# A change to a kernel

A Trainium2 kernel in raw Bass. Each change is traced through the code before it is run; then its result is given, and at the end why.

## The inputs

From the reference program:

~~~python
D_MODEL = 1024
BATCH = 1
SEQ = 256
DEPTH = 2
MLA_HEADS = 6
MLA_Q_RANK = 384
MLA_KV_RANK = 256
MLA_NOPE = 64
MLA_ROPE = 32
MLA_QK = MLA_NOPE + MLA_ROPE
MLA_V = 64
DIFF_HEADS = 4
DIFF_QK = 64
DIFF_V = 2 * DIFF_QK
GQA_HEADS = 6
GQA_KV_HEADS = 2
GQA_GROUP = GQA_HEADS // GQA_KV_HEADS
GQA_DIM = 64
GRID_W = 64
Q_BLOCK = 128
ROPE_THETA = 10000.0
EPS = 1e-6
FFN_HIDDEN = -(-(8 * D_MODEL) // (3 * 256)) * 256
IN_SIZES = [
    MLA_Q_RANK, MLA_KV_RANK, MLA_ROPE,
    DIFF_HEADS * 2 * DIFF_QK, DIFF_HEADS * 2 * DIFF_QK, DIFF_HEADS * DIFF_V,
    GQA_HEADS * GQA_DIM, GQA_KV_HEADS * GQA_DIM, GQA_KV_HEADS * GQA_DIM,
]
IN_WIDTH = sum(IN_SIZES)
IN_OFFSETS = [int(v) for v in np.cumsum(IN_SIZES)[:-1]]
MIX_WIDTH = MLA_HEADS * MLA_V + DIFF_HEADS * DIFF_V + GQA_HEADS * GQA_DIM
HEAD_DIM = 64
NA_HEADS = 8
NA_WIDTH = NA_HEADS * HEAD_DIM
NA_KH_MAX = 8
NA_KW = 16
NA_QCOLS = 16
NA_KCOLS = NA_QCOLS + NA_KW
SW_HEADS = 8
SW_KV_HEADS = 2
SW_WINDOW = 128
def setup_inputs(seed=0):
    out = dict(first_inputs(seed))
    for name, value in second_inputs(seed + 1).items():
        if name != "x":
            out[name + "_2"] = value
    return out
def setup_inputs(seed=0):
    import zlib
    import numpy as np
    out = dict(_drawn_inputs(seed))
    spreads = {}
    factors = {'mla_q_norm': 8.0,
     'mla_kv_norm': 8.0,
     'mla_q_gain': 8.0,
     'mla_k_gain': 8.0,
     'diff_q_gain': 4.109,
     'diff_k_gain': 3.832,
     'diff_out_gain': 4.325,
     'gqa_q_gain': 8.0,
     'gqa_k_gain': 8.0,
     'ffn_norm': 3.022,
     'emb_ln_g_2': 7.748,
     'emb_ln_b_2': 7.743,
     'b_gate_2': 34.288,
     'na_rpb_2': 8.0,
     'sw_sink_2': 64.0}
    for name, (base, spread) in spreads.items():
        noise = np.random.default_rng([zlib.crc32(name.encode()), seed]).standard_normal(out[name].shape)
        drawn = base * np.exp(spread * noise) if base else spread * noise
        out[name] = __import__('jax').numpy.asarray(drawn.astype(out[name].dtype))
    for name, factor in factors.items():
        out[name] = (out[name] * factor).astype(out[name].dtype)
    return out
~~~

## The kernel

This version passes the check below. Parts that the changes do not touch are left out, as marked.

~~~python
import math
from contextlib import ExitStack
import numpy as np
import concourse.bass as bass
from concourse import mybir
F32 = mybir.dt.float32
F32R = mybir.dt.float32r
I32 = mybir.dt.int32
U32 = mybir.dt.uint32
ALU = mybir.AluOpType
ACT = mybir.ActivationFunctionType
AX = mybir.AxisListType
P = 128
S = 256
TB = S // P
D = 1024
KD = D // P
# ... lines 18 to 50 left out
NE = 8
FFE = 3584
# ... lines 53 to 55 left out
RAW = 8
SPLIT = 4
AHEAD = SPLIT - 1
PERIOD = RAW
FC = 256
# ... lines 61 to 70 left out
H_FF1 = FF1 // FC * 6
H_L1 = H_IN1 + H_UQ + H_UKV + H_O + H_FF1
H_MIX2 = sum(halves_of(w) for _, w in chunks_in2()) + 2 * (W_NA // P) + D // P
H_EXP = FFE // FC * 6
# ... lines 75 to 78 left out
H_DENSE = LAYERS * H_L1 + 2 * H_MIX2 + H_FF1
MOE_AT = H_DENSE
TOTAL = MOE_AT + NE * H_EXP
assert 2 * H_EXP % PERIOD == 0 and MOE_AT % 2 == 0 and TOTAL % 2 == 0
# ... lines 83 to 86 left out
def stream_order():
# ... lines 88 to 98 left out
    for x in range(1, NE):
        a = MOE_AT + x * H_EXP
# ... lines 101 to 126 left out
E_HH = E_SIL + TB * FC
E_S = E_HH + TB * FC
# ... lines 129 to 146 left out
class Count:
# ... lines 148 to 151 left out
    def enter(self, i, per):
        self.saved.append((self.base, self.n, per))
        self.base = self.base + (i * per + self.n)
        self.n = 0
    def leave(self, trips):
        base, n, per = self.saved.pop()
        assert self.n == per, (self.n, per)
        self.base, self.n = base, n + trips * per
# ... lines 160 to 162 left out
class Stream:
    def __init__(self):
        self.s, self.periods = 0, 0
    def half(self, d=0):
        s = self.s + d
        return s, self.periods
    def done(self, d=0):
        return self.periods * PERIOD + (self.s + d + 1)
def build(nc, A):
    ctx = ExitStack()
    with ctx:
# ... lines 174 to 180 left out
        X = sb("X", [P, TB, D])
# ... lines 182 to 192 left out
        ident = sb("ident", [P, P])
        colg = sb("colg", [P, LAYERS, CGW])
        bcol = sb("bcol", [P, N_GATE])
        rw = sb("rw", [P, KD, 2 * NE], F32R)
        flag = sb("flag", [P, 8], I32)
        idx = sb("idx", [P, TB, 8], U32)
        bank = [ctx.enter_context(nc.psum_tensor(f"bank{i}", [P, 512], F32)) for i in range(8)]
# ... lines 200 to 211 left out
        HH = arena[:, E_HH:E_S].rearrange("p (t n) -> p t n", t=TB)
        SE = arena[:, E_S:E_S + TB * P].rearrange("p (t n) -> p t n", t=TB)
# ... lines 214 to 226 left out
        hT_hi, hT_lo = x_hi[:, KD:KD + 2, :], x_lo[:, KD:KD + 2, :]
# ... lines 228 to 242 left out
        CW, POS = sm(2 * XW), sm(2 * XW)
        MSK = sm(16)
        oh0, oh1, tmp8 = sm(16), sm(16), sm(16)
        cntm = sm(8)
# ... lines 247 to 252 left out
        tri, ones = tab[:, 2 * D:2 * D + P], tab[:, 2 * D + P:2 * D + 2 * P]
        router = sb("router", [P, KD, NE])
# ... lines 255 to 266 left out
        route_in = sem("route_in")
# ... lines 268 to 318 left out
        route = sem("route")
        pos_full = sem("pos_full")
        plan_done = sem("plan_done")
        se_ready = sem("se_ready")
        xe_full = sem("xe_full")
        xe_hi = sem("xe_hi")
        xe_lo = sem("xe_lo")
# ... lines 326 to 329 left out
        def split_hi(e, st, d):
            s, n = st.half(d)
            slot = s % RAW
            e.wait_ge(raw_in[slot], (n + (s // PERIOD + 1)) * 16)
# ... lines 334 to 340 left out
        def lo_ready(s, n=0):
            if s in POOL_LO:
                return lo_pool, POOL_BEFORE[s] + 1
            return lo_done, n * PERIOD + (s + 1 - POOL_BEFORE[min(s, TOTAL)])
        class Eng:
            def __init__(self, e, kind):
# ... lines 347 to 358 left out
                self.ff = Count()
                self.ln = Count()
                self.chain = Count()
            def link(self, ins):
                ins.then_inc(dve_step, 1)
                self.chain.n += 1
                self.e.wait_ge(dve_step, self.chain.at())
# ... lines 366 to 386 left out
        def tp_stage(E, src, blocks, k0, gain=None, parts=1, banks=(4, 5, 6, 7), between=None):
            e = E.e
            E.pairs = (blocks + 1) // 2
            for b0 in range(0, blocks, 2):
# ... lines 391 to 394 left out
                if E.kind == "pe":
                    wait(e, tp_lo, E.tp.at(1 - len(banks)))
                    for b in range(nb):
                        for tb in range(TB):
                            i = e.transpose(pb[:, b * S + tb * P:b * S + (tb + 1) * P],
                                            src[:, tb, (b0 + b) * P:(b0 + b + 1) * P], ident[:, :])
# ... lines 401 to 434 left out
        def need_rs(E, n=None):
            E.e.wait_ge(rs_ready, E.rs.at() if n is None else n)
        def square_sums(E):
            if E.kind == "act":
                for tb in range(TB):
                    i = nc.scalar.activation(junk[:, tb, :], X[:, tb, :], ACT.Square, accum_out=ssx[:, tb:tb + 1])
                i.then_inc(sq_done, 1)
        def row_scale(E, eps):
            if E.kind == "pool":
                e = E.e
                e.wait_ge(sq_done, E.xr.at(1))
                e.tensor_scalar(msx, ssx, 1.0 / D, eps, ALU.mult, ALU.add).then_inc(msx_done, 1)
# ... lines 447 to 451 left out
        def norm_transposes(E, gain, banks, first=False):
            tp_stage(E, X, KD, 0, gain, parts=2, banks=banks, between=E.prologue if first else None)
            square_sums(E)
            row_scale(E, EPS)
        def gemm_cols(E, width, evac_act, evac_dve, fresh=False, aside=None, kn=KD, b=None):
# ... lines 457 to 465 left out
            for hx in range(nh):
                if fresh:
# ... lines 468 to 488 left out
        def gemm_rows(E, nh, k0, b0=0):
# ... lines 490 to 501 left out
        def scalar_rows(E, fn, b0=0):
# ... lines 503 to 522 left out
        def sums(E, at, n, d, y):
            E.link(E.e.tensor_reduce(ms[:, at:at + TB * n], y.rearrange("p (m d) -> p m d", d=d), AX.X, ALU.add))
        def mean(E, at, n, d, whole):
            a, b = (1.0, EPS * d) if whole else (1.0 / d, EPS)
            return E.e.tensor_scalar(ms[:, at:at + n], ms[:, at:at + n], a, b, ALU.mult, ALU.add)
# ... lines 528 to 540 left out
        def unit(E, bk, dst, srcs, w=P, scale=1.0, gains=None, lag=1):
# ... lines 542 to 546 left out
            if E.kind == "pe":
                wait(e, qk_lo, E.qk.at(1 - lag))
                for b, src in enumerate(srcs):
                    for tb in range(TB):
                        i = e.transpose(pb[:, b * S + tb * P:b * S + (tb + 1) * P], src(tb), ident[:, :])
# ... lines 552 to 572 left out
        def attention(E, maps, aside, act_copies=False, units=None, lag=1):
# ... lines 574 to 591 left out
            for step in range(M + lag + 1):
# ... lines 593 to 596 left out
                if m < M:
# ... lines 598 to 611 left out
                    if E.kind == "dve":
                        e.wait_ge(s_full, g + 1)
                        if "bias" in a:
                            a["bias_wait"](E)
                            wait(e, p_ready, g + 1 - 2)
                            for tb in range(TB):
                                i = e.tensor_tensor_reduce(SS[:, m % 2, tb, :], sbk[:, tb * S:(tb + 1) * S],
                                                           a["bias"][:, tb, :], 1.0, -3.0e38, ALU.add, ALU.max,
# ... lines 620 to 623 left out
                        else:
                            E.link(e.tensor_reduce(mx[:, sc2], sbk[:, :].rearrange("p (t n) -> p t n", t=TB),
                                                   AX.X, ALU.max))
# ... lines 627 to 645 left out
                if 0 <= m < M:
                    g = E.map.at(m)
                    tbk = bank[2]
                    if E.kind == "pe":
# ... lines 650 to 653 left out
                        for kb in range(TB):
                            for tb in range(TB):
                                i = e.transpose(tbk[:, kb * S + tb * P:kb * S + (tb + 1) * P],
                                                PP[:, m % 2, tb, kb * P:(kb + 1) * P], ident[:, :])
# ... lines 658 to 661 left out
                if 0 <= m < M:
# ... lines 663 to 678 left out
                    if E.kind == "dve":
                        if "sink" in a:
                            E.link(e.tensor_tensor(psum_[:, sc2], psum_[:, sc2], esink[:, sc2], ALU.add))
# ... lines 682 to 687 left out
                        if a.get("minus"):
                            tt = t3[:, 0:TB * w].rearrange("p (t n) -> p t n", t=TB)
                            E.link(e.tensor_tensor(tt, src, r, ALU.mult))
                            i = e.tensor_tensor(a["out"], a["out"], tt, ALU.add)
# ... lines 692 to 704 left out
        def add_to_x(E, alpha, banks):
            e = E.e
            if E.kind == "dve":
                for c in range(2):
                    for tb in range(TB):
                        x = X[:, tb, c * 512:(c + 1) * 512]
                        i = e.scalar_tensor_tensor(x, x, alpha, banks[2 * tb + c][:, :], ALU.mult, ALU.add)
# ... lines 712 to 717 left out
        def first_layer(E, l):
# ... lines 719 to 741 left out
            def rotate(part, c, f, at):
# ... lines 743 to 754 left out
                if part == 1 and c == C_DQ:
                    rows_made["diff"] = E.rs.at()
                    if E.kind == "dve":
                        E.link(crossed(E, x, 8, f, [(0, DQ)], z, 0))
                        E.link(e.tensor_tensor(x, x, over_heads(CT[:, :, f:f + DQ], 8), ALU.mult))
                        e.tensor_tensor(x, x, z, ALU.add).then_inc(qk_src, 1)
                    E.qks.n += 1
                if part == 1 and c == C_DK and E.kind == "dve":
                    E.link(turned(E, x, 8, f, [(0, DQ)], heads_view(t1, 8, 64), z, 0))
                    E.link(e.tensor_tensor(t1, t1, t2, ALU.add))
# ... lines 765 to 769 left out
            def latent_squares(part):
# ... lines 771 to 784 left out
                if part == 1:
                    if E.kind == "dve":
                        e.wait_ge(hs_done, E.hs.at())
                        e.tensor_scalar(ms[:, at_l:at_l + 4], ms[:, at_l:at_l + 4], 1.0, EPS, ALU.mult,
                                        ALU.add).then_inc(ms_ready, 1)
                    rsqrt(E, at_l, 4)
                    rows_made["latent"] = E.rs.at()
            def latent_blocks(which):
# ... lines 793 to 796 left out
                places = [(pair_of(b_cq), 0, 2), (pair_of(b_cq + 2, 1), 2, 1),
                          ((x_hi[:, KD:KD + nk, :], x_lo[:, KD:KD + nk, :]), nq, nk)]
                dst, j, n = places[which]
# ... lines 800 to 808 left out
            def gain_column():
                if E.kind == "pe":
                    e.wait_ge(tab_in, (l + 1) * 48)
                    e.wait_ge(qk_lo, E.qk.at())
                    e.transpose(bank[0][:, 0:P], rowv[:, R_OG:R_OG + DV], ident[:, :]).then_inc(og_full, 1)
# ... lines 814 to 816 left out
            def chunk(j, aside, b=None):
# ... lines 818 to 826 left out
                gemm_cols(E, n, scale_act, scale_dve, fresh=c == 0, aside=aside, b=b)
# ... lines 828 to 883 left out
            def tables(part):
# ... lines 885 to 889 left out
                if E.kind == "dve" and part == 2:
                    for j in range(2):
                        a = R_LAM + 2 * j * DQ
                        i = e.tensor_tensor_reduce(t1[:, 0:DQ], rowv[:, a:a + DQ], rowv[:, a + DQ:a + 2 * DQ], 1.0, 0.0,
                                                   ALU.mult, ALU.add, lamv[:, j:j + 1])
# ... lines 895 to 899 left out
                if E.kind == "dve" and part == 3:
                    e.wait_ge(lam_exp, l + 1)
                    E.link(e.tensor_tensor(nlam[:, :], lame[:, 1:2], lame[:, 0:1], ALU.subtract))
                    E.link(e.tensor_scalar(nlam[:, :], nlam[:, :], -lambda_init, None, ALU.add))
# ... lines 904 to 923 left out
            def latent_heads(step):
# ... lines 925 to 936 left out
                if step == 1:
                    if E.kind == "dve":
# ... lines 939 to 941 left out
                        for tb in range(TB):
                            E.link(e.tensor_tensor_reduce(z[:, 0:MROPE], kr[:, tb, 0], kr[:, tb, 0], 1.0, 0.0,
                                                          ALU.mult, ALU.add, ssk[:, tb:tb + 1]))
                        m = ms[:, at_mk:at_mk + nq_].rearrange("p (t h) -> p t h", t=TB)
                        E.link(e.tensor_tensor(m, m, ssk.unsqueeze(2).to_broadcast([P, TB, MH]), ALU.add))
# ... lines 947 to 951 left out
                if step == 2 and E.kind == "dve":
# ... lines 953 to 955 left out
                    E.link(e.tensor_tensor(q4[:, :, :, MNOPE:MQK], q4[:, :, :, MNOPE:MQK], zq, ALU.add))
                if step == 3 and E.kind == "dve":
# ... lines 958 to 962 left out
                    E.link(e.tensor_tensor(kr1, kr1, kr2, ALU.add))
# ... lines 964 to 975 left out
            def grouped(part, c, h, f, at):
# ... lines 977 to 989 left out
                if part == 1 and c == C_GQ:
                    rows_made["gqa"] = E.rs.at()
                    if E.kind == "dve":
                        E.link(crossed(E, x, h, f, turns, z, 0))
                        E.link(e.tensor_tensor(x, x, over_heads(CT[:, :, f:f + GD], h), ALU.mult))
                        e.tensor_tensor(x, x, z, ALU.add).then_inc(qk_src, 1)
                        drain_dve(E)
                    E.qks.n += 1
                if part == 1 and c == C_GK and E.kind == "dve":
                    E.link(turned(E, x, h, f, turns, heads_view(y, h, GD), z, 0))
                    E.link(e.tensor_tensor(heads_view(y, h, GD), heads_view(y, h, GD), z, ALU.add))
# ... lines 1001 to 1166 left out
                maps.append(dict(q=(b_gq + h % gg, kv * 64, kv * 64 + 64), k=(b_gq + gg, kv * 64, kv * 64 + 64),
                                 rows=rows(at_g + 2 * (h % gg) + kv, GH), rows_made=lambda: rows_made["gqa"],
                                 width=GD, ready=lambda: ready[MH],
                                 v=lambda kb, kv=kv: H[:, kb, C_GV + kv * GD:C_GV + (kv + 1) * GD],
                                 out=O[:, :, MH * MV + DH * DV + h * GD:MH * MV + DH * DV + (h + 1) * GD]))
            attention(E, maps, fill, act_copies=True, units=units, lag=2)
            out_unit(2, 9, 1, 0)
            out_half(9)
            if E.kind == "dve":
                e.wait_ge(w_used, E.st.done(-1))
            add_to_x(E, 1.0, bank[4:8])
            norm_transposes(E, colg[:, l, CG_FFN:CG_FFN + KD], (0, 1))
            if l + 1 < LAYERS:
                pool_tables(E, l + 1)
            else:
                pool_ln(E, 0)
            tail = ffn(E, FF1 // FC, TB, scaled=True)
            if l + 1 == LAYERS:
                return tail
            tail(False)
# ... lines 1187 to 1193 stand in the diff
                if enter is not None:
                    enter(True)
                E.st.s += nc_ * 6 - (4 if enter is not None else 0) - (4 if tbs == TB else 0)
                E.ff.n += nc_ if tbs == TB else 0
# ... lines 1198 to 1205 stand in the diff
                        w = slice(j * 512, (j + 1) * 512)
                        for tb in range(tbs):
                            t = slice(t0 + tb * P, t0 + (tb + 1) * P)
                            i = mm3(e, bank[b0 + tb][:, :], x_hi[:, k, t], x_lo[:, k, t], wh[:, w], wl[:, w],
                                    k == 0, k == KD - 1)
                    return i
                if E.kind == "pe" and hx == 0 and not free:
                    wait(e, h_ready, E.ff.at())
# ... lines 1214 to 1220 stand in the diff
                    tr = [bank[2][:, f * T:(f + 1) * T] for f in range(2)]
                else:
                    tr = [bank[2 + f][:, 0:T] for f in range(2)]
                more = hook if hook is not None and step is not None else lambda step: None
# ... lines 1225 to 1232 stand in the diff
                    e.wait_ge(ht_full, n)
                    if tbs == 1:
                        i = nc.scalar.copy(hT_hi[:, :, 0:T], both)
                    else:
                        for f in range(2):
                            i = nc.scalar.copy(hT_hi[:, f, 0:T], tr[f])
                    (more(step) or i).then_inc(ht_hi, 1)
                if E.kind == "dve":
                    e.wait_ge(ht_hi, n)
                    if tbs == 1:
                        i = e.tensor_tensor(hT_lo[:, :, 0:T], both, hT_hi[:, :, 0:T].bitcast(F32), ALU.subtract)
                    else:
# ... lines 1245 to 1251 stand in the diff
                    for tb in range(tbs):
                        i = nc.scalar.activation(SIL[:, tb, :], bank[b0 + tb][:, 0:FC], ACT.Silu,
                                                 scale=rsx[:, tb:tb + 1] if scaled else 1.0)
                    i.then_inc(sil_done, 1)
                if E.kind == "dve":
                    e.wait_ge(sil_done, n)
                    for tb in range(tbs):
                        up = bank[b0 + tb][:, FC:2 * FC]
                        if scaled:
                            i = e.scalar_tensor_tensor(HH[:, tb, :], up, rsx[:, tb:tb + 1], SIL[:, tb, :],
                                                       ALU.mult, ALU.mult)
                        else:
                            i = e.tensor_tensor(HH[:, tb, :], SIL[:, tb, :], up, ALU.mult)
                    i.then_inc(h_ready, 1)
            def down(hx, first, last):
                def use(wh, wl):
                    for tb in range(tbs):
                        t = slice(tb * P, (tb + 1) * P)
                        for c in range(2):
                            w = slice(c * 512, (c + 1) * 512)
                            i = mm3(e, bank[4 + 2 * tb + c][:, :], hT_hi[:, hx, t], hT_lo[:, hx, t],
                                    wh[:, w], wl[:, w], first and hx == 0, last and hx == 1)
                    return i
                if E.kind == "pe" and hx == 0:
                    e.wait_ge(ht_lo, E.ff.at())
                E.half_step(use)
            def chunk(first=False, step=None, free=False):
                gu_half(0, free=free)
                gu_half(1)
                turn(step)
                gu_half(2)
                gu_half(3)
                act_mul()
                down(0, first, False)
                down(1, first, False)
                E.ff.n += 1
            if chain:
                for x in range(chain):
                    buf = x % 2
                    def pieces(step, x=x, buf=buf):
                        if 2 <= step < 2 + KD // 2 + 2:
                            if E.kind == "pe" and step == 2:
# ... lines 1294 to 1315 stand in the diff
                down(1, False, True)
                output(E, chain, 1 - chain % 2)
                return
            if enter is not None:
                def part(tb, hx, wh, wl):
                    t = slice(tb * P, (tb + 1) * P)
                    for j in range(2):
                        k = 2 * hx + j
                        w = slice(j * 512, (j + 1) * 512)
                        i = mm3(e, bank[early + tb][:, :], x_hi[:, k, t], x_lo[:, k, t], wh[:, w], wl[:, w],
                                k == 0, k == KD - 1)
                    return i
                enter(part)
            else:
                for hx in range(4):
                    gu_half(hx, fresh=hook is None, b0=early)
            if scaled and E.kind in ("act", "dve"):
                need_scale(E)
            act_mul(early)
            E.ff.n += 1
            if hook is not None:
                hook(0)
            last = nc_ if tbs == 1 else nc_ - 1
            for c in range(1, last):
                chunk(first=c == 1, step=c, free=c == 1 and tbs == TB)
            if tbs == 1:
                turn()
                down(0, False, True)
                down(1, False, True)
                return
            for hx in range(4):
                gu_half(hx)
                if hx == 1:
                    turn()
            act_mul()
            E.ff.n += 1
            return ffn_tail(E, turn, hT_hi, hT_lo)
        def ffn_tail(E, turn, a_hi, a_lo):
# ... lines 1354 to 1367 left out
            def tail(skew):
                if E.kind == "pe":
                    e.wait_ge(ht_lo, E.ff.at(-1))
# ... lines 1371 to 1373 left out
                    turn(hT=(b_hi, b_lo))
# ... lines 1375 to 1378 left out
                    e.wait_ge(ht_lo, E.ff.at())
# ... lines 1380 to 1390 left out
                if E.kind != "pool":
                    turn(hT=(b_hi, b_lo))
# ... lines 1393 to 1398 left out
        def ln_add(E, tb, alpha, banks, landed=None):
            e = E.e
            if E.kind == "dve":
                for c in range(2):
                    x = X[:, tb, c * 512:(c + 1) * 512]
                    if landed is not None:
                        e.wait_ge(landed, 1 + 2 * c + tb)
                    i = e.scalar_tensor_tensor(x, x, alpha, banks[2 * tb + c][:, :], ALU.mult, ALU.add,
                                               accum_out=sx[:, 2 * tb + c:2 * tb + c + 1])
                E.link(i)
                E.link(e.tensor_tensor(negmu[:, tb:tb + 1], sx[:, 2 * tb:2 * tb + 1], sx[:, 2 * tb + 1:2 * tb + 2],
                                       ALU.add))
                e.tensor_scalar(negmu[:, tb:tb + 1], negmu[:, tb:tb + 1], -1.0 / D, None, ALU.mult).then_inc(
                    mu_ready, 1)
        def ln_scale(E, tb):
# ... lines 1414 to 1416 left out
            if E.kind == "act":
                e.wait_ge(mu_ready, n)
                nc.scalar.activation(junk[:, tb, :], X[:, tb, :], ACT.Square, bias=negmu[:, one],
# ... lines 1420 to 1426 left out
        def ln_mid(E, tb):
            e = E.e
            if E.kind == "dve":
                e.wait_ge(lnb_in, E.ln.at(1) * 16)
                e.wait_ge(mu_ready, TB * E.ln.at() + tb + 1)
                E.link(e.scalar_tensor_tensor(XS[:, tb, :], X[:, tb, :], negmu[:, tb:tb + 1], GB[:, 0:D],
                                              ALU.add, ALU.mult))
        def ln_last(E, tb):
            e = E.e
            if E.kind == "dve":
                e.wait_ge(ln_rs, TB * E.ln.at() + tb + 1)
                for c in range(2):
                    w = slice(c * 512, (c + 1) * 512)
                    e.scalar_tensor_tensor(X[:, tb, w], XS[:, tb, w], rsx[:, tb:tb + 1],
                                           GB[:, D + c * 512:D + (c + 1) * 512], ALU.mult, ALU.add).then_inc(
                                               tp_src, 1)
        def tb_blocks(E, tb, banks):
            e = E.e
            t = slice(tb * P, (tb + 1) * P)
            for u in range(2):
# ... lines 1447 to 1449 left out
                if E.kind == "pe":
                    e.wait_ge(tp_src, E.src.at(2 * tb + u + 1))
                    for b in range(4):
                        k = 4 * u + b
                        i = e.transpose(pb[:, b * P:(b + 1) * P], X[:, tb, k * P:(k + 1) * P], ident[:, :])
# ... lines 1455 to 1462 left out
        def crossing(E, alpha, tail, part, routed=False):
# ... lines 1464 to 1527 left out
        def second_mixer(E, l, enter):
# ... lines 1529 to 1619 left out
            def bias_columns():
                if E.kind == "pe":
                    e.wait_ge(gb_in, (l + 1) * 16)
                    e.transpose(bank[4][:, 0:N_GATE], GT[0:N_GATE, N_GATE - 3, 0:P],
                                ident[0:N_GATE, 0:N_GATE]).then_inc(bc_full, 1)
# ... lines 1625 to 1627 left out
            def rotary():
                if E.kind == "dve":
# ... lines 1630 to 1633 left out
                    for tb in range(TB):
# ... lines 1635 to 1645 left out
                        E.link(e.tensor_tensor(x, y, z, ALU.add))
# ... lines 1647 to 1688 left out
            def gated(j):
# ... lines 1690 to 1692 left out
                if E.kind == "dve":
# ... lines 1694 to 1699 left out
                    e.tensor_tensor(z, z, g, ALU.add).then_inc(yg_src, 1)
# ... lines 1701 to 1722 left out
            enter(values_part)
# ... lines 1724 to 1833 left out
        def split_router(E):
            e = E.e
            if E.kind == "act":
                nc.scalar.copy(rw[:, :, 0:NE], router[:, :, :]).then_inc(rw_split, 1)
            if E.kind == "dve":
                e.wait_ge(rw_split, 1)
                e.tensor_tensor(rw[:, :, NE:2 * NE], router[:, :, :], rw[:, :, 0:NE].bitcast(F32),
# ... lines 1841 to 1843 left out
        def logits(E, tb):
            t = slice(tb * P, (tb + 1) * P)
            o = bank[0][:, tb * 2 * NE:(tb + 1) * 2 * NE]
# ... lines 1847 to 1850 left out
        def moe(E, enter):
            e = E.e
            enter(None, True)
# ... lines 1854 to 1858 left out
            if E.kind == "dve":
                e.wait_ge(lg_full, 1)
                E.link(e.tensor_reduce(lg.rearrange("p (t n) -> p t n", t=TB), bank[0][:, 0:4 * NE].rearrange(
                    "p (t a n) -> p t n a", t=TB, a=2), AX.X, ALU.add))
# ... lines 1863 to 1867 left out
                E.link(i)
                E.link(e.tensor_copy(ixf.rearrange("p (t n) -> p t n", t=TB), idx[:, :, :]))
                m3 = m8.rearrange("p (t n) -> p t n", t=TB)
                x3 = ixf.rearrange("p (t n) -> p t n", t=TB)
                io = iota8.unsqueeze(1).to_broadcast([P, TB, 8])
                v3 = lambda a: a.rearrange("p (t n) -> p t n", t=TB)
                e.tensor_tensor(v3(oh0), io, x3[:, :, 0:1].to_broadcast([P, TB, 8]), ALU.is_equal)
                e.tensor_tensor(v3(oh1), io, x3[:, :, 1:2].to_broadcast([P, TB, 8]), ALU.is_equal)
                e.tensor_tensor(dv.unsqueeze(2), m3[:, :, 1:2], m3[:, :, 0:1], ALU.subtract).then_inc(top_done, 1)
                e.wait_ge(exp_done, 1)
                E.link(e.tensor_scalar(w1, ev, 1.0, None, ALU.add))
                E.link(e.reciprocal(w0, w1))
                E.link(e.tensor_tensor(w1, w0, ev, ALU.mult))
                e.memset(CW, 0.0)
                E.link(e.memset(POS, -1.0))
                cw3, ps3 = [a.rearrange("p (t n) -> p t n", t=TB)[:, :, 0:NE] for a in (CW, POS)]
                e.tensor_tensor(cw3, v3(oh0), w0.unsqueeze(2).to_broadcast([P, TB, 8]), ALU.mult)
                E.link(e.tensor_tensor(v3(tmp8), v3(oh1), w1.unsqueeze(2).to_broadcast([P, TB, 8]), ALU.mult))
                E.link(e.tensor_tensor(cw3, cw3, v3(tmp8), ALU.add))
                e.tensor_tensor(MSK, oh0, oh1, ALU.add).then_inc(route, 1)
# ... lines 1888 to 1910 stand in the diff
                with e.If(over > 0):
                    experts(E, 1)
                    if E.kind == "pe":
                        e.wait_ge(ye_ready, 2 * NE)
            if E.kind == "pe":
                e.wait_ge(ye_left, NE)
                scatter(E, 1, last=True)
        def select(E, e_col, part, buf):
            e = E.e
            if E.kind == "dve":
                for tb in range(TB):
                    pos = POS[:, tb * XW:(tb + 1) * XW][:, e_col]
                    e.tensor_scalar(SE[:, tb, :], iota[:, part * P:(part + 1) * P], pos, None, ALU.is_equal)
                for tb in range(TB):
                    cw = CW[:, tb * XW:(tb + 1) * XW][:, e_col]
                    i = e.tensor_copy(cw_in[:, 2 * buf + tb:2 * buf + tb + 1], cw)
                i.then_inc(se_ready, 1)
        def gather_piece(E, p, buf, out=bank[2][:, 2 * P:4 * P]):
            e = E.e
            o3 = out.rearrange("p (k n) -> p k n", n=P)
            t = slice(buf * P, (buf + 1) * P)
            if E.kind == "pe":
                if p > KD // 2:
                    for tb in range(TB):
                        i = e.matmul(out[:, 0:1], SE[:, tb, :], cw_in[:, 2 * buf + tb:2 * buf + tb + 1],
                                     start=tb == 0, stop=tb == TB - 1)
                    return i
                for j in range(2):
                    o = out[:, j * P:(j + 1) * P]
                    if p < KD // 2:
                        k = 2 * p + j
                        for tb in range(TB):
                            i = e.matmul(o, X[:, tb, k * P:(k + 1) * P], SE[:, tb, :], start=tb == 0,
                                         stop=tb == TB - 1)
                    else:
                        i = e.transpose(o, SE[:, j, :], ident[:, :])
                return i
            if E.kind == "act":
                if p < KD // 2:
                    return nc.scalar.copy(x_hi[:, 2 * p:2 * p + 2, t], o3)
                if p == KD // 2:
                    return nc.scalar.copy(SET[:, buf, :], out)
                return nc.scalar.copy(cw_slot[:, buf:buf + 1], out[:, 0:1])
            if E.kind == "dve" and p < KD // 2:
                return e.tensor_tensor(x_lo[:, 2 * p:2 * p + 2, t], o3, x_hi[:, 2 * p:2 * p + 2, t].bitcast(F32),
                                       ALU.subtract)
        def scatter(E, buf, first=False, last=False):
            e = E.e
            def onto(c, tb):
                for part in (YE_hi, YE_lo):
                    i = e.matmul(sum_bank[2 * tb + c][:, :], SET[:, buf, tb * P:(tb + 1) * P],
                                 part[:, c * 512:(c + 1) * 512], start=first and part is YE_hi,
                                 stop=last and part is YE_lo, skip_group_check=True)
                return i
            if not last:
                for tb in range(TB):
                    for c in range(2):
                        onto(c, tb)
                return
            onto(0, 0).then_inc(sc_full, 1)
            onto(0, 1).then_inc(sc_full, 1)
# ... lines 1972 to 1983 stand in the diff
                    if p == 0:
                        e.wait_ge(se_ready, part * (NE + 1) + 1)
                        if part:
                            e.wait_ge(ye_ready, NE)
                    elif p >= KD // 2:
                        e.wait_ge(xe_lo, n - 2)
                    gather_piece(E, p, 0, out).then_inc(xe_full, 1)
                if E.kind == "act":
                    e.wait_ge(xe_full, n)
                    gather_piece(E, p, 0, out).then_inc(xe_hi, 1)
                if E.kind == "dve":
# ... lines 1995 to 2015 stand in the diff
            def hook(step):
                if step == 0:
                    select(E, nxt, part, 1 - buf)
                    if E.kind == "pe":
                        e.wait_ge(ye_ready, n - 1)
                        scatter(E, 1 - buf)
                        e.wait_ge(se_ready, n + (part + 1))
                elif 2 <= step < 2 + pieces:
                    return gather_piece(E, step - 2, 1 - buf)
            ffn(E, FFE // FC, 1, buf * P, hook)
            output(E, n, buf)
        def output(E, n, buf):
            e = E.e
            if E.kind == "act":
                e.wait_ge(w_used, E.st.done(-1))
                for c in range(2):
                    nc.scalar.mul(YE_hi[:, c * 512:(c + 1) * 512], bank[4 + c][:, :], cw_slot[:, buf:buf + 1]).then_inc(
                        ye_hi if c else ye_left_hi, 1)
            if E.kind == "dve":
                for c in range(2):
                    w = slice(c * 512, (c + 1) * 512)
                    e.wait_ge(ye_hi if c else ye_left_hi, n)
                    e.scalar_tensor_tensor(YE_lo[:, w], bank[4 + c][:, :], cw_slot[:, buf:buf + 1],
                                           YE_hi[:, w].bitcast(F32), ALU.mult, ALU.subtract).then_inc(
                                               ye_ready if c else ye_left, 1)
        def program(E):
# ... lines 2042 to 2063 left out
            for l in range(LAYERS):
                tail = second_mixer(E, l, entering(tail, alpha))
                alpha = ALPHA
                if l == 0:
                    tail = ffn(E, FF1 // FC, TB, enter=entering(tail, alpha))
# ... lines 2069 to 2078 left out
        def pool_ln(E, n):
            if E.kind == "pool":
# ... lines 2081 to 2083 left out
                if n == 0:
                    e.dma_start(tri, A["tri"]).then_inc(route_in, 16)
                    e.dma_start(ones, A["ones"]).then_inc(route_in, 16)
                e.dma_start(GB, A["lngb"][n:n + 1, :].to_broadcast([P, 2 * D])).then_inc(lnb_in, 16)
        def pool_mixer(E, l):
# ... lines 2089 to 2091 left out
            if l:
                e.wait_ge(o_done, LAYERS * N_MAP1 + l * N_MAP2)
                e.wait_ge(h_ready, (LAYERS + l) * (FF1 // FC))
# ... lines 2095 to 2111 left out
        def _(sp):
            sp.dma_start(X[:, :, :], A["x"].rearrange("(t p) n -> p t n", p=P)).then_inc(x_in, 16)
            sp.dma_start(ident[:, :], A["ident"]).then_inc(first_in, 16)
# ... lines 2115 to 2133 left out
            for h in range(LEAD):
                sp.wait_ge(*lo_ready(TOTAL + h - RAW))
                load((TOTAL + h) % RAW, (MOE_AT + h) // 2, h % 2)
            sp.wait_ge(plan_done, 1)
            over = sp.value_load(flag[0:1, 0:1], min_val=0, max_val=1)
            with sp.If(over > 0):
                n = TOTAL - MOE_AT
                rounds2 = (n - LEAD) // RAW
                with sp.Fori(0, rounds2) as i:
                    for h in range(LEAD, LEAD + RAW):
                        sp.wait_ge(*lo_ready(TOTAL + h - RAW, i))
                        load((TOTAL + h) % RAW, bass.ds(i * (RAW // 2) + (MOE_AT + h) // 2, 1), h % 2)
                for h in range(LEAD + rounds2 * RAW, n + LEAD):
                    sp.wait_ge(*lo_ready(TOTAL + h - RAW))
                    load((TOTAL + h) % RAW, (MOE_AT + h % n) // 2, h % 2)
            for tb in range(TB):
                for c in range(2):
                    w = slice(c * 512, (c + 1) * 512)
                    sp.wait_ge(tp_src, SOURCES - 3 + 2 * tb + c)
                    sp.dma_start(A["out"].rearrange("(t p) n -> p t n", p=P)[:, tb, w], X[:, tb, w]).then_inc(out_done, 16)
# ... lines 2154 to 2179 left out
def _ffn(wg, wu, wd):
    n = wg.shape[1] // FC
    def gu(c):
        s = slice(c * FC, (c + 1) * FC)
        return _halves_cols(np.concatenate([wg[:, s], wu[:, s]], 1), 512)
    def dn(c):
        return _halves_rows(wd[c * FC:(c + 1) * FC])
    out = [gu(0)]
    for c in range(1, n):
        out += [gu(c), dn(c - 1)]
# ... lines 2190 to 2205 left out
def _layout(a):
# ... lines 2207 to 2218 left out
    for l in range(LAYERS):
# ... lines 2220 to 2224 left out
        else:
            for x in range(NE):
# ... lines 2227 to 2243 left out
    one, zero = np.ones((S, MNOPE), np.float32), np.zeros((S, MNOPE), np.float32)
# ... lines 2245 to 2254 left out
    out["router"] = np.ascontiguousarray(f("moe_router_2")[0].reshape(KD, P, NE).transpose(1, 0, 2)).reshape(P, KD * NE)
# ... lines 2256 to 2266 left out
    out["ident"] = np.eye(P, dtype=np.float32)
    out["iota"] = np.broadcast_to(t.astype(np.float32), (P, S))
    out["iota8"] = np.broadcast_to(np.arange(NE, dtype=np.float32), (P, NE))
    out["tri"] = np.triu(np.ones((P, P), np.float32), 1)
    out["ones"] = np.ones((P, P), np.float32)
# ... lines 2272 to 2283 left out
~~~

## The check

Each version is built for the chip and then run in the instruction-level simulator with its race detector on. The run must end, and the outputs must be finite and agree with the reference within bounds. A version can fail by a data race, a semaphore race, a deadlock, NaN or inf, wrong values, a read of memory that it has not written, or a refusal by the build. The simulator fills memory that was never written with NaN and refuses most reads of bytes that still belong to an earlier tile. The race detector takes semaphore waits and drains, with what follows from them, as order. Queue order serves between TensorE's matmuls and transposes, except in the row-tile case below; on another engine it does not order a compute instruction's write after an earlier compute instruction's read, whatever the distance. It also counts as data races, when nothing orders them, two engines on one PSUM bank and 32-partition quadrant, reads included; two matmuls from different row tiles of one tiling mode into one bank and quadrant; and two Pool instructions in which different Q7 cores both read or both write the same 16 partitions, the cores being counted from each operand's start partition. A wait on an engine's compute instruction covers its earlier compute instructions. Most reads of SBUF or PSUM bytes last written under another tensor's name are refused, padding included.

## Change 1, to the kernel above

~~~diff
--- before.py
+++ after.py
@@ -1187,7 +1187,7 @@
             if E.kind == "dve":
                 e.wait_ge(w_used, E.st.done(-1))
             add_to_x(E, 1.0, bank[4:8])
-        def ffn(E, nc_, tbs, t0=0, hook=None, scaled=False, chain=0, enter=None):
+        def ffn(E, nc_, tbs, t0=0, hook=None, scaled=False, chain=0, enter=None, opening=None):
             e = E.e
             T = tbs * P
             if E.kind == "pool":
@@ -1198,8 +1198,8 @@
                 if tbs == TB:
                     return ffn_tail(E, None, None, None)
                 return
-            early = 2 if tbs == TB else (4 if chain else 0)
-            def gu_half(hx, fresh=False, t0=t0, b0=0, free=False):
+            early = 2 if tbs == TB else 0
+            def gu_half(hx, fresh=False, t0=t0, b0=0, free=False, tbs=tbs):
                 def use(wh, wl):
                     for j in range(2):
                         k = 2 * hx + j
@@ -1214,7 +1214,7 @@
                 if fresh:
                     need(E, 2 * hx)
                 E.half_step(use)
-            def turn(step=None, hook=hook, hT=(hT_hi, hT_lo)):
+            def turn(step=None, hook=hook, hT=(hT_hi, hT_lo), gathered=False):
                 n = E.ff.at()
                 hT_hi, hT_lo = hT
                 if tbs == 1:
@@ -1225,8 +1225,12 @@
                 if E.kind == "pe":
                     e.wait_ge(h_ready, n)
                     for f in range(2):
-                        for tb in range(tbs):
-                            i = e.transpose(tr[f][:, tb * P:(tb + 1) * P], HH[:, tb, f * P:(f + 1) * P], ident[:, :])
+                        for tb in range(TB if gathered else tbs):
+                            if gathered:
+                                i = e.matmul(tr[f], HH[:, tb, f * P:(f + 1) * P], SE[:, tb, :], start=tb == 0,
+                                             stop=tb == TB - 1)
+                            else:
+                                i = e.transpose(tr[f][:, tb * P:(tb + 1) * P], HH[:, tb, f * P:(f + 1) * P], ident[:, :])
                     (more(step) or i).then_inc(ht_full, 1)
                 both = bank[2][:, 0:2 * T].rearrange("p (f n) -> p f n", f=2)
                 if E.kind == "act":
@@ -1245,7 +1249,7 @@
                         for f in range(2):
                             i = e.tensor_tensor(hT_lo[:, f, 0:T], tr[f], hT_hi[:, f, 0:T].bitcast(F32), ALU.subtract)
                     (more(step) or i).then_inc(ht_lo, 1)
-            def act_mul(b0=0):
+            def act_mul(b0=0, tbs=tbs):
                 n = E.ff.at(1)
                 if E.kind == "act":
                     e.wait_ge(w_used, E.st.done(-1))
@@ -1294,22 +1298,27 @@
                                 e.wait_ge(se_ready, x + 2)
                             return gather_piece(E, step - 2, 1 - buf)
                     for c in range(nc_):
-                        b0 = 0 if x or c else early
+                        if not x and not c:
+                            opening(lambda hx: gu_half(hx, t0=0, b0=6, free=True, tbs=TB),
+                                    lambda: act_mul(6, TB))
+                            E.ff.n += 1
+                            continue
                         for hx in range(4):
-                            gu_half(hx, t0=buf * P, b0=b0, free=x == 0 and c < 2)
-                            if hx == 1 and (x or c):
-                                turn(c, pieces)
-                        act_mul(b0)
+                            if not x and c == 1 and E.kind == "pe":
+                                e.wait_ge(xe_lo, hx + 1)
+                            gu_half(hx, t0=buf * P, free=x == 0 and c < 2)
+                            if hx == 1:
+                                turn(c, pieces, gathered=not x and c == 1)
+                        act_mul()
                         if x and c == 1 and E.kind == "pe":
                             e.wait_ge(ye_ready, x)
                             scatter(E, 1 - buf, first=x == 1)
-                        if x or c:
-                            down(0, c == 1, c == 0)
-                            down(1, c == 1, c == 0)
+                        down(0, c == 1, c == 0)
+                        down(1, c == 1, c == 0)
+                        if c == (0 if x else 1):
+                            select(E, slice(x + 1, x + 2), 0, 1 - buf)
                         if c == 0:
-                            select(E, slice(x + 1, x + 2), 0, 1 - buf)
-                            if x:
-                                output(E, x, 1 - buf)
+                            output(E, x, 1 - buf)
                         E.ff.n += 1
                 turn()
                 down(0, False, True)
@@ -1888,23 +1897,43 @@
             if E.kind == "act":
                 e.wait_ge(top_done, 1)
                 nc.scalar.activation(ev, dv, ACT.Exp).then_inc(exp_done, 1)
-            if E.kind == "pe":
-                e.wait_ge(route_in, 32)
-                e.wait_ge(route, 1)
-                e.matmul(bank[2][:, 0:8], tri[:, :], MSK[:, 0:8], start=True, stop=True)
-                e.matmul(bank[2][:, 8:16], ones[:, :], MSK[:, 0:8], start=True, stop=False)
-                e.matmul(bank[2][:, 8:16], tri[:, :], MSK[:, 8:16], start=False, stop=True)
-                e.matmul(bank[2][:, 16:24], ones[:, :], MSK[:, 0:8], start=True, stop=False)
-                e.matmul(bank[2][:, 16:24], ones[:, :], MSK[:, 8:16], start=False, stop=True).then_inc(pos_full, 1)
-            if E.kind == "dve":
-                e.wait_ge(pos_full, 1)
-                E.link(e.tensor_scalar(ps3, bank[2][:, 0:16].rearrange("p (t n) -> p t n", t=TB), 1.0, None, ALU.add))
-                E.link(e.tensor_tensor(ps3, ps3, v3(MSK), ALU.mult))
-                E.link(e.tensor_scalar(ps3, ps3, -1.0, None, ALU.add))
-                E.link(e.tensor_reduce(cntm[:, 0:1], bank[2][:, 16:24], AX.X, ALU.max))
-                E.link(e.tensor_scalar(cntm[:, 1:2], cntm[:, 0:1], float(P) + 0.5, None, ALU.is_gt))
-                e.tensor_copy(flag[:, 0:1], cntm[:, 1:2]).then_inc(plan_done, 1)
-            experts(E, 0)
+            def places():
+                if E.kind == "pe":
+                    e.wait_ge(route_in, 32)
+                    e.wait_ge(route, 1)
+                    e.matmul(bank[2][:, 0:8], tri[:, :], MSK[:, 0:8], start=True, stop=True)
+                    e.matmul(bank[2][:, 8:16], ones[:, :], MSK[:, 0:8], start=True, stop=False)
+                    e.matmul(bank[2][:, 8:16], tri[:, :], MSK[:, 8:16], start=False, stop=True)
+                    e.matmul(bank[2][:, 16:24], ones[:, :], MSK[:, 0:8], start=True, stop=False)
+                    e.matmul(bank[2][:, 16:24], ones[:, :], MSK[:, 8:16], start=False, stop=True).then_inc(pos_full, 1)
+                if E.kind == "dve":
+                    e.wait_ge(pos_full, 1)
+                    E.link(e.tensor_scalar(ps3, bank[2][:, 0:16].rearrange("p (t n) -> p t n", t=TB), 1.0, None, ALU.add))
+                    E.link(e.tensor_tensor(ps3, ps3, v3(MSK), ALU.mult))
+                    E.link(e.tensor_scalar(ps3, ps3, -1.0, None, ALU.add))
+                    E.link(e.tensor_reduce(cntm[:, 0:1], bank[2][:, 16:24], AX.X, ALU.max))
+                    E.link(e.tensor_scalar(cntm[:, 1:2], cntm[:, 0:1], float(P) + 0.5, None, ALU.is_gt))
+                    e.tensor_copy(flag[:, 0:1], cntm[:, 1:2]).then_inc(plan_done, 1)
+            def opening(gu, act):
+                if E.kind == "pe":
+                    gu(0)
+                    gu(1)
+                    places()
+                    gu(2)
+                    arrive(E, 0, range(0, 3))
+                    gu(3)
+                    arrive(E, 0, range(3, KD // 2 + 2))
+                else:
+                    gu(0)
+                    places()
+                    select(E, slice(0, 1), 0, 0)
+                    gu(1)
+                    gu(2)
+                    arrive(E, 0, range(0, 3))
+                    gu(3)
+                    act()
+                    arrive(E, 0, range(3, KD // 2 + 2))
+            ffn(E, FFE // FC, 1, chain=NE, opening=opening)
             if E.kind in ("pe", "act", "dve"):
                 e.wait_ge(plan_done, 1)
                 over = e.value_load(flag[0:1, 0:1], min_val=0, max_val=1)
@@ -1972,12 +2001,11 @@
             e.wait_ge(ye_ready, NE)
             onto(1, 0).then_inc(sc_full, 1)
             onto(1, 1).then_inc(sc_full, 1)
-        def experts(E, part):
+        def arrive(E, part, ps):
             e = E.e
             pieces = KD // 2 + 2
-            select(E, slice(0, 1), part, 0)
             banks = (0, 4, 5, 2, 5, 2)
-            for p in range(pieces):
+            for p in ps:
                 n = part * pieces + p + 1
                 out = bank[banks[p]][:, 2 * P:4 * P]
                 if E.kind == "pe":
@@ -1995,21 +2023,23 @@
                     e.wait_ge(xe_hi, n)
                     i = gather_piece(E, p, 0, out)
                     (i if i is not None else e.engine_nop()).then_inc(xe_lo, 1)
+        def experts(E, part):
+            e = E.e
+            pieces = KD // 2 + 2
+            select(E, slice(0, 1), part, 0)
+            arrive(E, part, range(pieces))
             if E.kind == "pe":
                 e.wait_ge(xe_lo, part * pieces + KD // 2)
             s0 = E.st.s
-            if part == 0:
-                ffn(E, FFE // FC, 1, chain=NE)
-            else:
-                with e.Fori(0, NE // 2) as x:
-                    E.st.s = MOE_AT
-                    E.st.periods = x * (2 * H_EXP // PERIOD) + NE * H_EXP // PERIOD
-                    E.ff.enter(x, 2 * (FFE // FC))
-                    for buf in range(2):
-                        expert(E, 1, buf, x * 2 + (NE + buf + 1), bass.ds(x * 2 + (buf + 1), 1))
-                    E.ff.leave(NE // 2)
-                E.st.s = s0
-                E.st.periods = 0
+            with e.Fori(0, NE // 2) as x:
+                E.st.s = MOE_AT
+                E.st.periods = x * (2 * H_EXP // PERIOD) + NE * H_EXP // PERIOD
+                E.ff.enter(x, 2 * (FFE // FC))
+                for buf in range(2):
+                    expert(E, 1, buf, x * 2 + (NE + buf + 1), bass.ds(x * 2 + (buf + 1), 1))
+                E.ff.leave(NE // 2)
+            E.st.s = s0
+            E.st.periods = 0
         def expert(E, part, buf, n, nxt):
             e = E.e
             pieces = KD // 2 + 2
~~~

### Trace

1. Hunks in order.
- `ffn` signature: adds `opening`.
- `early` becomes 0 for `tbs == 1`; `gu_half` takes `tbs` (banks `b0+tb`).
- `turn`: with `gathered`, a matmul of `HH[:, tb]` against `SE[:, tb]` into bank 2 replaces the transpose.
- `act_mul` takes `tbs` (`SIL`, `HH`, `sil_done`, `h_ready`).
- Chain loop: (x=0, c=0) calls `opening` on banks 6 and 7 over 256 tokens; `xe_lo` waits at (0,1); `select` for expert 1 moves to c=1; `output` loses its guard `if x`.
- `moe`: the position code becomes `places()`; `opening` interleaves `gu`, `places`, `select`, `arrive`, `act`.
- `arrive` is split from `experts`; banks (0,4,5,2,5,2); `xe_full`, `xe_hi`, `xe_lo`.
- `experts` keeps only the `Fori` path.

2. The lost guard. Does `output(E, 0, 1)` now run at x=0? The loop takes `continue` at x=0, c=0, so `if c == 0: output(...)` is met only for x=1..7. With the final `output(E, chain, ...)` that makes 8 calls, as before.

3. Counts. `gu(0..3)` runs on all three engines: four `half_step`s. `act()` increments `sil_done` and `h_ready` once, `E.ff.n += 1` once. With n0 the count at entry, `act_mul(6, TB)` uses n0+1; `turn` at c=1 waits `h_ready >= n0+1`. `se_ready` is 1 after the opening, 2 after c=1 of x=0, 3 after c=0 of x=1, 9 after x=7; `pieces` waits x+2, first at step 2. `xe_*` run 1..6. The totals agree.

4. Are the dense `x_hi`/`x_lo` blocks overwritten while `gu` reads them? `gu(hx)` reads k=2hx, 2hx+1, tokens 0:256. `arrive` piece p<4 has ScalarE write `x_hi[:, 2p:2p+2, 0:128]` after `xe_full >= p+1`. TensorE order: gu0, gu1, places, gu2, p0, p1, p2, gu3, p3, p4, p5. Piece 2 (k=4,5) follows gu2, piece 3 (k=6,7) follows gu3. The Trainium skill, "PSUM — Partial Sum Buffer", states that matmuls start and complete in program order, so `xe_full` covers the earlier reads. The `x_lo` write follows `xe_hi`. The lines that fill the dense blocks (behind `enter(None, True)`) are left out.

5. Deadlock in the opening? TensorE p0 waits `se_ready >= 1`; VectorE runs `places` and `select` after only gu(0), needing `pos_full`, which follows TensorE gu1. TensorE gu1 needs halves s+0, s+1 split. With `AHEAD = 3`, and `gu(0)` on the other engines splitting ahead, these come before `places`; the body of `half_step` is left out. TensorE p4 waits `xe_lo >= 3`, given before VectorE gu(3). p5 waits `xe_lo >= 4`, which VectorE gives after `act()`, which needs `w_used` of gu3, issued before p3. No cycle appears.

6. Banks in `arrive`. Bank 2: `places` writes columns 0:24, VectorE reads them, then `select` increments `se_ready`, which TensorE meets at p0 before p3 writes bank 2. Bank 5: p2 is read through `xe_lo = 3`; p4 waits n-2 = 3. Bank 2 at p5 waits `xe_lo >= 4`. Both close on printed waits.

7. Banks 6, 7. Groups open at gu0 and close at gu3; `places` and `arrive` use 0, 2, 4, 5, so no `start` clears them. ScalarE reads after `w_used`, VectorE after `sil_done`. Their earlier readers sit in `crossing`, which is left out; `free=True` skips only the `h_ready` wait. The next writer is `scatter` at x=1 through `sum_bank`, long after `h_ready`.

8. (x=0, c=1), bank 0. gu_half(0) waits `xe_lo >= 1`, which ends the reads of p0 in bank 0; hx=3 waits 4. TensorE had already waited for 4 at p5, so all of `x_hi`, `x_lo` k=0..7 is ready.

9. The gathered `turn`. `tr[f]` is `bank[2][:, f*128:(f+1)*128]`, lhsT 128×128 fp32, rhs 128×128 fp32, the same form as `gather_piece`. The two groups are sequential, so the second `start` clears bits of a finished group only. `HH` holds both token blocks, written by `act_mul(6, TB)`. The result is `hT[f, slot]`, equal to gathering first. `SE` still holds expert 0: the next `select` follows VectorE's wait on `ht_hi`, which follows `ht_full`.

10. Is bank 2 free when that matmul writes it? Piece 5 writes `bank[2][:, 256:257]` and increments `xe_full` to 6. ScalarE then runs `nc.scalar.copy(cw_slot[:, buf:buf + 1], out[:, 0:1])`, a read of bank 2 on all 128 partitions, with `xe_hi = 6`; `xe_lo = 6` follows. TensorE's waits between p5 and `turn`: `xe_lo >= 1`, `xe_lo >= 2`, the weight waits of halves s+4 and s+5, and `h_ready >= n0+1`. In the new order ScalarE runs `act()` before `arrive(3..5)`, and so does VectorE, so `h_ready = n0+1` precedes the p5 copy and covers nothing of it. In the passing code all six pieces came before the first `act_mul`, so `sil_done` and then `h_ready` ordered the p5 read before the first `turn`. That chain is gone.

11. Do the weight waits close it? The split code is left out; the printed constants are `SPLIT = 4`, `AHEAD = SPLIT - 1`. Splitting 3 ahead, the steps gu(0)..gu(3) produce halves s+3..s+6, all before `arrive(3..5)`. Halves s+4 and s+5 are then ready before the p5 copy, and the first half split after it is s+7, needed at gu_half(3), after `turn`. No printed wait asks for `xe_hi` or `xe_lo` of 5 or 6 ahead of the write. The Trainium skill, "PSUM — Partial Sum Buffer", states that two engines on one bank and quadrant collide even on disjoint columns: here TensorE writes columns 0:256 and ScalarE reads column 256, unordered.

12. Bank 5 after p4. ScalarE reads it into `SET` (`xe_hi = 5`). The next write is `down(0)` at c=1, after `ht_lo`, which follows ScalarE's `ht_hi` copy, later on that queue than p4; the wait covers it. Bank 4 (p1) closes the same way.

13. `cw_in`, `SE` rewrite at c=1. TensorE p4, p5 read them before `ht_full`, which VectorE inherits through `ht_hi`. The write goes to columns 2, 3 of `cw_in`. Ordered.

14. `HH` and `SIL` rewrite at c=1. VectorE waits `sil_done`, after `w_used` of gu_half(3), later on TensorE than the gathered matmul. `SIL[:, 0]` is rewritten after that `w_used`, which follows TensorE's `h_ready` wait. No gap here.

15. Weighing. Counts, values, operands and liveness hold on the printed lines. One gap stands: the gathered matmul of (x=0, c=1) into bank 2 against ScalarE's read of bank 2 for piece 5, with no wait between them. It is structural and met on the unconditional path, so the detector should report it. Only a shorter lookahead in the unseen `half_step` could close it by accident. The forecast is a PSUM bank data race.

Verdict before the run: it fails with a data race (chance of passing: 22 in 100).

### Result

The version failed with a data race.

~~~text
PsumBankConflict: PSUM bank conflict (core 0): Activation READ(bank2) and the earlier PE WRITE(bank2) both use PSUM bank 2, partitions 0-31, and nothing orders them: the earlier instruction is PE instruction #7024 and engine Activation is only synchronized with PE instructions through #7009.
Prior Instruction I-10713 :  PE Matmult out=[dt.float32@bank2_set+128:[[512, 128], [1, 128]]] in=[dt.float32@arena_set+1024:[[11328, 128], [1, 128]], dt.float32@arena_set+640:[[11328, 128], [1, 128]]] start_tensor_calc=True stop_tensor_calc=False tile_size=(128, 128) tile_position=(0, 0) 
Current Instruction I-20302 : ACT TensorCopy wait:S[xe_full]>=6 out=[dt.float32@small_set+543:[[768, 128], [1, 1]]] in=[dt.float32@bank2_set+256:[[512, 128], [1, 1]]]  update:S[xe_hi]++1
  F
~~~

## Trying a fix

Steps 10 and 11 found it: I-10713 is the gathered matmul for f=1 (PE #7024), and I-20302 is piece 5's ScalarE copy, synchronized with PE only through #7009. TensorE must wait for `xe_hi` 6, that copy's own increment, before its first gathered write.

~~~diff
--- before.py
+++ after.py
@@ -1225,4 +1225,6 @@
                 if E.kind == "pe":
                     e.wait_ge(h_ready, n)
+                    if gathered:
+                        e.wait_ge(xe_hi, KD // 2 + 2)
                     for f in range(2):
                         for tb in range(TB if gathered else tbs):
~~~

`KD // 2 + 2` is 6, and the sixth `xe_hi` increment belongs to the copy out of bank 2, so both gathered groups come after that read. Piece 3's VectorE read already ended under `xe_lo >= 4`. ScalarE's copy needs only the TensorE matmul of piece 5, issued earlier, so no cycle forms. The remaining risk is a fault behind this one, in the left-out `half_step` or in the earlier users of banks 6 and 7. Chance of passing: 85 in 100.

The patched version passed the check.

The pass shows that the check finds no fault, in printed or left-out code, once the copy precedes the gathered matmuls; the patched version was not run on a chip. The patch cures the fault and gives up the forbidden overlap. "TensorE must wait for `xe_hi` 6" is too strict: `xe_lo` 6 follows it, so a wait on that would serve as well. "needs only the TensorE matmul of piece 5" omits `act()`, ahead of the copy on ScalarE's queue and waiting on `gu(3)`, also issued earlier. ScalarE's `gu` steps stand ahead of the copy too; their body is the left-out `half_step`, so there the claim that no cycle forms rests on the run and not on printed lines.

## Why change 1 failed

Two engines must not use one PSUM bank and 32-partition quadrant at once, even on disjoint columns; this stands in the check and in the Trainium skill, "PSUM — Partial Sum Buffer". Before the change, all six pieces preceded the first `act_mul`, so `sil_done` and then `h_ready` ordered the copy before `turn`. The change put `act()` ahead of pieces 3 to 5, and no other wait took its place. On a chip (not run), an overlap in time would raise `PSUM_COLLISION` and could corrupt `cw_slot`.

The trace in hindsight. Steps 10 and 11 decided it, and both hold: the first found that `h_ready` no longer covers the copy, the second added the bank rule for disjoint columns.

Step 11 inferred the lookahead of the left-out `half_step` from `AHEAD`; the message settles that the weight waits do not order the pair. Steps 4, 5 and 7 rested on left-out lines (those behind `enter(None, True)`, `half_step`, `crossing`, `sum_bank`). The patched version passes, so the check found no fault there; that says nothing of the chip.

To carry over. When a change moves an engine's last access to a PSUM bank behind the instruction whose semaphore used to release the next engine to use the same bank and 32-partition quadrant, list the waits which that next engine makes before its access. Confirm that one of them follows the earlier access, directly or through other waits, even where both only read or the columns differ.
